# A change to a kernel

A Trainium2 kernel in raw Bass. Each change is traced through the code before it is run; then its result is given, and at the end why.

## The inputs

From the reference program:

~~~python
D_MODEL = 1024
BATCH = 1
SEQ = 256
DEPTH = 1
CHUNK = 64
N_META = 16
BLOCK = math.gcd(N_META, CHUNK)
N_MIXERS = 2
N_LAYERS_A = (DEPTH + N_MIXERS - 1) // N_MIXERS
N_LAYERS_B = DEPTH // N_MIXERS
EPS = 1e-6
D_FF = 2816
A_HEADS = 8
A_DK = D_MODEL // 2 // A_HEADS
A_DV = D_MODEL // A_HEADS
A_CONV = 4
A_QK = A_HEADS * A_DK
A_V = A_HEADS * A_DV
A_COLS = 2 * A_QK + 2 * A_V + 2 * A_HEADS
B_HEADS = 8
B_DK = 128
B_DV = D_MODEL // B_HEADS
B_F = B_HEADS * B_DK
B_I = B_HEADS * B_DV
B_COLS = 2 * B_F + 2 * B_I
DEPTH_2 = 2
HEAD_DIM = 64
N_ATT_HEADS = 8
ATT_WIDTH = N_ATT_HEADS * HEAD_DIM
N_CONV_GROUPS = 8
CONV_WIDTH = 512
MIX_WIDTH = ATT_WIDTH + CONV_WIDTH
IN_COLS = 4 * ATT_WIDTH + 4 * CONV_WIDTH
CONV_K = 3
DILATED_CONFIGS = ((128, 1), (512, 4), (2048, 16))
NUM_BUCKETS = 32
MAX_DISTANCE = 1024
Q_BLOCK = 128
_drawn_inputs = setup_inputs
def setup_inputs(seed=0):
    out = dict(first_inputs(seed))
    for name, value in second_inputs(seed + 1).items():
        if name != "x":
            out[name + "_2"] = value
    return out
def setup_inputs(seed=0):
    import zlib
    import numpy as np
    out = dict(_drawn_inputs(seed))
    spreads = {}
    factors = {'a_conv_b': 3.932, 'rel_bias_2': 3.425, 'post_norm_g_2': 4.11}
    for name, (base, spread) in spreads.items():
        noise = np.random.default_rng([zlib.crc32(name.encode()), seed]).standard_normal(out[name].shape)
        drawn = base * np.exp(spread * noise) if base else spread * noise
        out[name] = __import__('jax').numpy.asarray(drawn.astype(out[name].dtype))
    for name, factor in factors.items():
        out[name] = (out[name] * factor).astype(out[name].dtype)
    return out
~~~

## The kernel

This version passes the check below. Parts that the changes do not touch are left out, as marked.

~~~python
from contextlib import ExitStack
from functools import partial
import numpy as np
import concourse.bass as bass
from concourse import mybir
F32 = mybir.dt.float32
F32R = mybir.dt.float32r
ALU = mybir.AluOpType
ACT = mybir.ActivationFunctionType
AX_X = mybir.AxisListType.X
P = 128
D = 1024
KT = D // P
S = 256
NMETA = 16
T = S + NMETA
DFF = 2816
NF = DFF // P
NH = 8
EPS = 1e-6
NEG = -1.0e30
CH = 1024
NB_FFN = 2 * NF + NF
NB_A = 25 + 8
NB_L = 40
NCHUNK = 2 * NB_FFN + NB_A + 2 * NB_L
NADA = 48
V_NG = 0
V_CW = V_NG + 48
V_CB = V_CW + 32
V_BADA = V_CB + 8
V_PRE = V_BADA + 48
V_POST = V_PRE + 16
V_CW2 = V_POST + 16
V_C = V_CW2 + 24
V_GB = V_C + 8
NVEC = V_GB + 2
C_ID = 0
C_ONE = C_ID + 128
C_MASK = C_ONE + 128
C_E3 = C_MASK + 272
C_FOLD = C_E3 + 8
NCONST = C_FOLD + 128
def bucket_of(rel):
    n = np.abs(rel)
    nf = np.maximum(n, 1).astype(np.float32)
    large = 8 + (np.log(nf / np.float32(8)) / np.float32(np.log(1024 / 8)) * np.float32(8)).astype(np.int32)
    large = np.minimum(large, 15)
    return np.where(rel > 0, 16, 0) + np.where(n < 8, n, large)
def shape_constants():
# ... lines 51 to 54 left out
    c[:, C_MASK:C_MASK + 272] = np.where(p <= np.arange(272)[None, :], 0.0, NEG)
    for h in range(NH):
        c[h:72:32, C_E3 + h] = 1.0
    c[:, C_FOLD:C_FOLD + 128] = np.tile(np.eye(32), (4, 4))
# ... lines 59 to 66 left out
class Eng:
    def __init__(self, sem):
        self.sem, self.n, self.ops, self.seen = sem, 0, [], {}
    def wait(self, *marks):
        for m in marks:
            if m is not None and self.seen.get(id(m[0]), 0) < m[1]:
                self.seen[id(m[0])] = m[1]
                self.ops.append((None, m))
    def __call__(self, fn, *after):
        self.wait(*after)
        self.n += 1
        self.ops.append((fn, (self.sem, 1)))
        return (self.sem, self.n)
    def quiet(self, fn, *after):
        self.wait(*after)
        self.ops.append((fn, None))
    def dma(self, fn, mark, *after):
        self.wait(*after)
        self.ops.append((fn, (mark[0], 16)))
        return mark
    def replay(self, eng):
        for fn, m in self.ops:
            if fn is None:
                eng.wait_ge(m[0], m[1])
            elif m is None:
                fn()
            else:
                fn().then_inc(m[0], m[1])
def build(nc, xT, wst, wada, vec, cst, tab, rb, outT):
    ctx = ExitStack()
    with ctx:
        def sb(name, shape, dt=F32, c=ctx):
            return c.enter_context(nc.sbuf_tensor(name, shape, dt))
        def sem(name):
            return ctx.enter_context(nc.semaphore(name))
        NRAW, NW, NADR = 5, 5, 3
# ... lines 103 to 130 left out
        eps0 = sb("eps0", [P, 4])
        Bt = sb("Bt", [P, NH, 384])
        ps = ctx.enter_context(nc.psum_tensor("ps", [P, 8, 512], F32))
        se = {k: sem("s_" + k) for k in ("pe", "act", "dve", "pool")}
# ... lines 135 to 143 left out
        drt = nc.dram_tensor("bias_rows", [NH, 512], F32)
        m_x = []
        def load_x(q):
            m_x.extend(2 * [sp.dma(partial(nc.sync.dma_start, hT[:, 2 * q:2 * q + 2, :], xT[:, 2 * q:2 * q + 2, :]),
                                   (s_x[q], 16))])
# ... lines 149 to 151 left out
        def load():
            c = st["load"]
            st["load"] += 1
            m = (s_raw[c % NRAW], 16 * (c // NRAW + 1))
            landed[c] = sp.dma(partial(nc.sync.dma_start, raw[:, c % NRAW, :], wst[c]), m, freed.get(c - NRAW))
        def advance(upto):
            while st["split"] <= min(upto, NCHUNK - 1):
                c = st["split"]
                st["split"] += 1
                while st["load"] < min(c + NRAW, NCHUNK):
                    load()
                r, a, b = raw[:, c % NRAW, :], w1[:, c % NW, :], w2[:, c % NW, :]
                m = upper[c] = act(partial(nc.scalar.copy, a, r), landed[c], used.get(c - NW))
                split[c] = freed[c] = dve(partial(nc.vector.tensor_tensor, b, r, a.bitcast(F32), ALU.subtract),
                                          m, landed[c], used.get(c - NW))
        def chunk(ahead=NW - 1):
            c = st["use"]
            st["use"] += 1
            if ahead:
                advance(c + ahead)
            pe.wait(split[c])
            return c
        def done_chunk(c, mark):
            used[c] = mark
        free = {b: None for b in range(8)}
        rot = [0]
        def take():
            b = rot[0] % 4
            rot[0] += 1
            return b
        def tile_products(out, c, kt, x1, x2, first, last, mark):
            o = (kt % 8) * P
            a, b = w1[:, c % NW, o:o + P], w2[:, c % NW, o:o + P]
            pe.quiet(partial(nc.tensor.matmul, out, a, x1, start=first, stop=False))
            pe.quiet(partial(nc.tensor.matmul, out, a, x2, start=False, stop=False))
            f = partial(nc.tensor.matmul, out, b, x1, start=False, stop=last)
            return pe(f) if mark else pe.quiet(f)
        HB = 3
        ready = []
        def head(x1, x2, n, high, low, order=range(KT), hook=None, nb=HB):
            c_ = [chunk(0 if i else NW - 1) for i in range(nb)]
            b_ = [take() for _ in range(nb)]
            pe.wait(*[free[b] for b in b_])
            if high is um1:
                dense(6)
            order = list(order)
            for i, kt in enumerate(order[:KT - 1]):
# ... lines 199 to 202 left out
                for b, c in zip(b_, c_):
                    for w in (w1, w2):
                        pe.quiet(partial(nc.tensor.matmul, ps[:, b, 0:n], w[:, c % NW, o:o + P], x1[:, kt, :],
                                         start=i == 0 and w is w1, stop=False))
                pe.wait(low[kt])
                for b, c in zip(b_, c_):
                    pe.quiet(partial(nc.tensor.matmul, ps[:, b, 0:n], w1[:, c % NW, o:o + P], x2[:, kt, :],
                                     start=False, stop=False))
            if hook:
# ... lines 212 to 218 left out
        def block(x1, x2, n, mid=None, at=KT - 2, ahead=NW - 1):
            if ready:
                return ready.pop(0)
            b = take()
            c = chunk(ahead)
            pe.wait(free[b])
            for kt in range(KT):
                if mid and kt == at:
                    mid()
                m = tile_products(ps[:, b, 0:n], c, kt, x1[:, kt, :], x2[:, kt, :], kt == 0, kt == KT - 1,
                                  kt == KT - 1)
            done_chunk(c, m)
            return b, m
        def row_of_tiles(n_out, n_k, x1, x2, n, evac, after, paired=True):
# ... lines 233 to 239 left out
            for j in range(n_out):
                b = take()
                pe.wait(free[b])
                for kt in range(n_k):
                    if j == n_out - 1 and n == T and kt in (8, 12, 16):
                        first_boundary_sums(kt // 4 - 2)
                    elif j == n_out - 1 and n == S and kt == n_k // 2:
                        early_sums(n, paired)
                    pe.wait(after[kt] if j == 0 else None)
# ... lines 249 to 259 left out
        def ada_load():
            k = ad["load"]
            ad["load"] += 1
            adr = sb_adr[k // 24]
            ada_land[k] = sp.dma(partial(nc.sync.dma_start, adr[:, k % NADR, :], wada[k]),
                                 (s_ada[k % NADR], 16 * (k // NADR + 1)), ada_used.get(k - NADR))
# ... lines 266 to 278 left out
        def ada_fold(third, acc, tr):
            a = slice(1024 * third, 1024 * third + 1024)
            m = dve(partial(nc.vector.transpose, tr[:, a], acc[:, a]), acc_m[third])
            part_m[third] = dve(partial(nc.vector.tensor_reduce, part[:, 32 * third:32 * third + 32],
                                        tr[:, a].rearrange("p (c f) -> p c f", f=32), AX_X, ALU.add),
                                m, part_m.get("used"))
        def ada_sums(l):
            pe.wait(free[4], m_fold, *[part_m[t] for t in range(3)])
            m = pe(partial(nc.tensor.matmul, ps[:, 4, 256:352], cs[:, C_FOLD:C_FOLD + 128], part[:, :], start=True,
                           stop=True))
            part_m["used"] = m
            for a in range(4):
                p = slice(32 * a, 32 * a + 32)
                mm = dve(partial(nc.vector.tensor_tensor, mod[p, 24 * l:24 * l + 24], ps[p, 4, 256 + a:352:4],
                                 vc[p, V_BADA + 24 * l:V_BADA + 24 * l + 24], ALU.add), m, m_vec)
            free[4] = mod_m[l] = mm
        def warm(count):
            pe.wait(free[4], m_cst)
            for _ in range(count):
                pe.quiet(partial(nc.tensor.matmul, ps[:, 4, 0:128], ones, ones, start=True, stop=True))
        def dense(count):
            pe.wait(free[4], m_dz)
            for _ in range(count):
                pe.quiet(partial(nc.tensor.matmul, ps[:, 4, 0:256], dz[:, 0:128], dz[:, :], start=True, stop=True))
        mod_m, part_m = {}, {}
        sqr, sgr, hyr = [None] * 4, [None] * 2, [None] * 2
        state = {"sqi": 0}
        def tok_tiles(n):
            return [(0, 128), (128, 256)] + ([(256, 272)] if n == T else [])
        def sum_tiles(n):
            return [(16, 144), (144, 272), (0, 16)] if n == T else [(0, 128), (128, 256)]
        SUM_Y, SUM_G, SUM_C = (0, 2, 4), (1, 3, 5), (0, 1, 2)
        def column_sums(bank, src, n, w, cols, first, last, *after):
            pe.wait(*after, free[bank] if first else None)
            tt = sum_tiles(n)
            nw = w[1] - w[0]
            for j, (a, e) in enumerate(tt):
                f = partial(nc.tensor.matmul, ps[0:e - a, bank, cols[j]:cols[j] + nw], src[:, a:e],
                            wts[:, w[0]:w[1]], start=(first and j == 0), stop=last, skip_group_check=True)
                m = pe(f) if j == len(tt) - 1 else pe.quiet(f)
            return m
        W_ONE, W_TWO = (0, 1), (1, 2)
        late = []
        def evac_tile(src, n, off, k, gain, gw, after, paired):
            i, i2 = state["sqi"] % 4, state["sqi"] % 2
            state["sqi"] += 1
            h, y = hT[:, k, off:off + n], yg[:, k, 0:n]
# ... lines 326 to 328 left out
            if k == 0 and pooled:
                state["ya"] = act(partial(nc.scalar.activation, sqa[:, 0, 0:n], src, ACT.Square), after,
                                  state.get("early"))
                if paired:
                    state["ga"] = act(partial(nc.scalar.activation, sqa[:, 1, 0:n], src, ACT.Square, scale=gain))
            else:
                q = act(partial(nc.scalar.activation, sq[:, i, 0:n], src, ACT.Square), after, sqr[i])
            if not pooled:
                w = (W_MIX + 2 * k, W_MIX + 2 * k + 2)
                def row_sums():
                    sqr[i] = state["sum"] = column_sums(7, sq[:, i, :], n, w, SUM_Y, k == 0, last, q)
                if not last:
                    late.append(row_sums)
            elif 0 < k and not last:
                sqr[i] = state["ya"] = pool(partial(nc.gpsimd.tensor_tensor, sqa[:, 0, 0:n], sqa[:, 0, 0:n],
                                                    sq[:, i, 0:n], ALU.add), q, state["ya"])
                if paired:
                    q = act(partial(nc.scalar.activation, sqg[:, i2, 0:n], src, ACT.Square, scale=gain), sgr[i2])
                    sgr[i2] = state["ga"] = pool(partial(nc.gpsimd.tensor_tensor, sqa[:, 1, 0:n], sqa[:, 1, 0:n],
                                                         sqg[:, i2, 0:n], ALU.add), q, state["ga"])
            if not last:
                my = act(to_yg, after)
                if paired and k == 0:
                    state["ca"] = dve(partial(nc.vector.tensor_tensor, sqa[:, 2, 0:n], y, h, ALU.mult), my,
                                      state.get("early"))
                elif paired:
                    c = dve(partial(nc.vector.tensor_tensor, hyg[:, i2, 0:n], y, h, ALU.mult), my, hyr[i2])
                    hyr[i2] = state["ca"] = dve(partial(nc.vector.tensor_tensor, sqa[:, 2, 0:n], sqa[:, 2, 0:n],
                                                        hyg[:, i2, 0:n], ALU.add), c, state["ca"])
                return my
            c = None
# ... lines 360 to 362 left out
            else:
# ... lines 364 to 369 left out
                else:
                    row_sums()
                c = dve(partial(nc.vector.scalar_tensor_tensor, hyg[:, i2, 0:n], src, gain, h, ALU.mult,
                                ALU.mult), q, hyr[i2])
                hyr[i2] = state["sum_c"] = column_sums(5, hyg[:, i2, :], n, W_TWO, SUM_C, False, True, c)
            return act(to_yg, after, c)
        def early_sums(n, paired):
            while late:
                late.pop(0)()
            if "ya" in state:
                column_sums(7, sqa[:, 0, :], n, W_ONE, SUM_Y, True, False, state.pop("ya"))
                state["early"] = (pe.sem, pe.n)
                if paired:
                    state["early"] = column_sums(7, sqa[:, 1, :], n, W_ONE, SUM_G, False, False, state["ga"])
        def first_boundary_sums(part):
            if part == 0:
                state["early"] = column_sums(7, sqa[:, 0, :], T, W_ONE, SUM_Y, True, False, state.pop("ya"))
            elif part == 1:
                state["early"] = column_sums(7, sqa[:, 1, :], T, W_ONE, SUM_G, False, False, state["ga"])
            else:
                state["early"] = column_sums(5, sqa[:, 2, :], T, W_TWO, SUM_C, True, False, state["ca"])
        def spread(bank, n, col, m):
            for j, (a, e) in enumerate(sum_tiles(n)):
                mm = pe(partial(nc.tensor.transpose, ps[:, bank, a:e], col[0:e - a, j:j + 1].broadcast_to([e - a, P]),
                                cs[0:e - a, C_ID:C_ID + e - a]), m, free[bank])
            return mm
# ... lines 396 to 408 left out
        def rms_pair(n, eps_of=None):
# ... lines 410 to 433 left out
            r1 = spread(6, n, rst, m1)
            rows = [P, P, 16]
            dve.wait(mc, m1)
            for j in range(nt):
                p = rows[j]
                g, c = SUM_G[j], 6 + SUM_C[j]
                mt = dve(partial(nc.vector.scalar_tensor_tensor, sst[0:p, j:j + 1], sums[0:p, g:g + 1],
                                 rst[0:p, j:j + 1], sums[0:p, c:c + 1], ALU.mult, ALU.add))
            dve.wait(mt)
            for j in range(nt):
                p = rows[j]
                mt = dve(partial(nc.vector.scalar_tensor_tensor, msh[0:p, j:j + 1], sst[0:p, j:j + 1],
                                 rst[0:p, j:j + 1], msh[0:p, j:j + 1], ALU.mult, ALU.add), state.get("pow2"))
            mt = dve(partial(nc.vector.tensor_scalar, msh[:, 0:nt], msh[:, 0:nt], EPS, None, ALU.max), mt)
            m2 = state["pow2"] = pool(partial(nc.gpsimd.tensor_tensor, rst2[:, 0:nt], msh[:, 0:nt], eps3[:, 0:nt],
                                              ALU.pow), mt, state.get("bc2"))
            if n == T:
                bias_rows(1)
# ... lines 452 to 486 left out
            def scaled(k):
                if k < KT:
                    mul[k] = dve(partial(nc.vector.tensor_tensor, yg[:, k, 0:n], yg[:, k, 0:n], ps[:, 6, 0:n],
                                         ALU.mult), r1, ygm[k])
                    if k == KT - 1:
                        free[6] = mul[k]
            def added(k):
                if k < KT:
                    eng, e = (dve, nc.vector) if k in (0, 4) else (pool, nc.gpsimd)
                    res[k] = eng(partial(e.tensor_tensor, hT[:, k, off:off + n], hT[:, k, off:off + n],
                                         yg[:, k, 0:n], ALU.add), mul[k], hm[k])
            def step(k):
                if k == 0:
                    scaled(0)
                    added(0)
                scaled(k + 1)
                added(k + 1)
            normalise(n, off, gain, shift, r2, res, extra, step, 5)
            return [res[k] for k in range(KT)]
        def low(out, n):
            k, i, a, s = out.pop(0)
            if s is None:
                m = dve(partial(nc.vector.tensor_tensor, u2[:, k, 0:n], tmp[:, i, 0:n],
                                                        u1[:, k, 0:n].bitcast(F32), ALU.subtract), a)
            else:
                m = dve(partial(nc.vector.scalar_tensor_tensor, u2[:, k, 0:n], tmp[:, i, 0:n], s,
                                                               u1[:, k, 0:n].bitcast(F32), ALU.add,
                                                               ALU.subtract), a)
            tmpr[i] = m
            um[k] = m
        first, r0 = {}, tmp[:, 2, :]
        def first_input(k):
            g = vc[:, V_NG + k:V_NG + k + 1]
            um1[k] = act(partial(nc.scalar.mul, u1[:, k, :], hT[:, k, :], g), m_x[k], m_vec)
            um[k] = dve(partial(nc.vector.scalar_tensor_tensor, u2[:, k, :], hT[:, k, :], g,
                                u1[:, k, :].bitcast(F32), ALU.mult, ALU.subtract), um1[k], m_x[k], m_vec)
        first_pooled = 5
        def first_square(k):
# ... lines 525 to 529 left out
            if k < first_pooled:
                sqr[i] = first["acc"] = pool(partial(nc.gpsimd.tensor_tensor, sqa[:, 0, :], sqa[:, 0, :],
                                                     sq[:, i, :], ALU.add), q, first["acc"])
            elif k == first_pooled:
                first["sq"] = q
            else:
# ... lines 536 to 538 left out
        def first_sums():
            i = (KT - 1) % 4
            state["early"] = column_sums(7, sqa[:, 0, :], T, W_ONE, SUM_Y, True, False, first["acc"], m_wts)
            m = sqr[i] = column_sums(7, sq[:, i, :], T, W_ONE, SUM_Y, False, True, first["sq"])
            m = dve(partial(nc.vector.tensor_scalar, sst[:, 0:2], ps[:, 7, 0:4:2], EPS, None, ALU.add), m)
            m = dve(partial(nc.vector.tensor_scalar, sst[0:16, 2:3], ps[0:16, 7, 4:5], EPS, None, ALU.add))
            free[7] = m
            dve.wait(m)
            dve(partial(nc.vector.tensor_copy, msh[:, 0:3], sst[:, 0:3]))
            dve(partial(nc.vector.tensor_scalar, eps0[:, 0:3], sst[:, 0:3], EPS, None, ALU.mult))
            first["pow"] = state["pow"] = pool(partial(nc.gpsimd.tensor_tensor, rst[:, 0:3], sst[:, 0:3],
                                                       eps3[:, 0:3], ALU.pow), m, m_eps)
        def first_spread():
            m = state["bc"] = spread(6, T, rst, first["pow"])
            first["r"] = free[6] = dve(partial(nc.vector.tensor_copy, r0, ps[:, 6, 0:T]), m)
# ... lines 554 to 564 left out
        dve.wait(m_sst)
        m_th = act(partial(nc.scalar.activation, tmp[:, 0, 0:8], vc[:, V_C:V_C + 8], ACT.Tanh, scale=0.5), m_vec)
        m_t = dve(partial(nc.vector.scalar_tensor_tensor, tmp[:, 1, 0:8], tmp[:, 0, 0:8], 1.0, vc[:, V_C:V_C + 8],
                                                         ALU.add, ALU.mult), m_th, m_vec)
# ... lines 569 to 576 left out
        W_MIX = 6
        def gain_weight(c, g, n=1):
            dve(partial(nc.vector.scalar_tensor_tensor, wts[:, c + 1:c + 2 * n:2], g, 1.0 / D, g, ALU.mult, ALU.mult),
                (dve.sem, dve.n))
            return (c, c + 2)
# ... lines 582 to 600 left out
        def bias_rows(half):
            if half == 0:
                br_m["bank"] = take()
            b, a = br_m["bank"], slice(256 * half, 256 * half + 256)
            pe.wait(m_tb, m_rb, free[b])
            m = pe(partial(nc.tensor.matmul, ps[0:8, b, a], rbs[:, :], tb[:, a], start=True, stop=True,
                           skip_group_check=True))
            if half == 1:
                m = free[b] = act(partial(nc.scalar.copy, brow, ps[0:8, b, :]), m)
                dst = bass.AP(tensor=drt, offset=0, ap=[[512, NH], [1, 512]])
                br_m["d"] = sp.dma(partial(nc.sync.dma_start, dst, brow), (s_in[5], 16), m)
        def bias_tile(h, w):
            src = bass.AP(tensor=drt, offset=512 * h, ap=[[1, P], [1, 384]])
            return sp.dma(partial(nc.sync.dma_start, Bt[:, h, :], src), (s_in[5], 32 + 16 * h), w)
        br_m = {}
        def first_blocks(x1, x2):
            out = []
            def f(w, c, kt, x, **kw):
                return partial(nc.tensor.matmul, ps[:, b, 0:T], w[:, c % NW, kt * P:kt * P + P], x[:, kt, :], **kw)
            for c in range(2):
                st["use"] += 1
                b = take()
                if c:
                    advance(NW - 1)
# ... lines 625 to 642 left out
            def sums():
                pe.wait(m_cst)
                first_sums()
# ... lines 646 to 648 left out
        def ffn(n, gh_of, guard, hm, off, gw):
# ... lines 650 to 668 left out
            def finish():
                j, m = pend.pop(0)
                i = j % 2
                a = act(partial(nc.scalar.copy, h1[:, j, :], hf[:, i, :]), m)
                hmk[j] = hfr[i] = dve(partial(nc.vector.tensor_tensor, h2[:, j, :], hf[:, i, :],
                                                                 h1[:, j, :].bitcast(F32), ALU.subtract), a)
# ... lines 675 to 679 left out
            for j in range(NF):
                i = j % 2
                if j and (n == S or j % 3):
                    ada_step(acc)
                bg, mg = early.pop(0) if early else block(x1, x2, n)
                if n == S:
                    s = free[bg] = act(partial(nc.scalar.activation, si[:, i, :], ps[:, bg, 0:n], ACT.Silu), mg,
                                       hfr[i])
                bu, mu = early.pop(0) if early else block(x1, x2, n)
                if n == T:
                    z = free[bg] = dve(partial(nc.vector.tensor_tensor, zg[:, i, :], ps[:, bg, 0:n], r0, ALU.mult),
                                       mg, first["r"], sir[i])
                    s = sir[i] = act(partial(nc.scalar.activation, si[:, i, :], zg[:, i, :], ACT.Silu), z, hfr[i])
                m = free[bu] = dve(partial(nc.vector.tensor_tensor, hf[:, i, :], si[:, i, :], ps[:, bu, 0:n],
                                                                   ALU.mult), s, mu, hfr[i])
                pend.append((j, m))
                if len(pend) > 1:
                    finish()
            ustate["use"] = mu
            finish()
            act.wait(m_gh)
            def evac(j, b, mk):
                while j < 4 and 0 < ad["use"] % 24 < ((17, 20, 22, 24) if n == T else (22, 23, 24, 24))[j]:
                    ada_step(acc)
                if 3 <= j < 6:
                    ada_fold(j - 3, acc, sb_adr[-1].rearrange("p a c -> p (a c)"))
                if j == 6:
                    ada_sums(0 if n == T else 1)
                free[b] = ygm[j] = evac_tile(ps[:, b, 0:n], n, off, j, gh_of(j), gw, mk, True)
            ygm = {}
            row_of_tiles(KT, NF, h1, h2, n, evac, hmk)
            return ygm
        def add_back(n, off, ygm, hm):
            r = rms_broadcast(n)
            res, mul = {}, {}
            def add(k):
                eng, e = (pool, nc.gpsimd) if k in (1, 3, 5) else (dve, nc.vector)
                res[k] = eng(partial(e.tensor_tensor, hT[:, k, off:off + n], hT[:, k, off:off + n],
                                     yg[:, k, 0:n], ALU.add), mul[k], hm[k])
            for k in range(KT):
                mul[k] = dve(partial(nc.vector.tensor_tensor, yg[:, k, 0:n], yg[:, k, 0:n], ps[:, 6, 0:n],
                                     ALU.mult), r, ygm[k])
                if k:
                    add(k - 1)
            free[6] = mul[KT - 1]
            add(KT - 1)
            return [res[k] for k in range(KT)]
        def vg(i):
            return lambda k: vc[:, V_NG + 8 * i + k:V_NG + 8 * i + k + 1]
        hm = m_x
        ygm = ffn(T, lambda j: gh[:, j:j + 1], None, hm, 0, w_ffn[0])
        hm = add_and_normalise(T, 0, ygm, hm, vg(2), None, eps_of=eps0)
        m_G = {}
        ax = ExitStack()
        zp = sb("zp", [P, 2, T + 3], F32, ax)
        cv = sb("cv", [P, 2, T], F32, ax)
        qk = sb("qk", [P, 8, T], F32, ax)
        vT = sb("vT", [P, 2, T], F32, ax)
        Vs = sb("Vs", [P, 3, NH, 130], F32, ax)
        SW = sb("SW", [P, 4, 640], F32, ax)
        ytm = sb("ytm", [P, 2, 2, P], F32, ax)
        og = sb("og", [P, NH, S], F32, ax)
        y1 = sb("y1", [P, NH, S], F32R, ax)
        y2 = sb("y2", [P, NH, S], F32R, ax)
        g8 = sb("g8", [8, 6, T], F32, ax)
        rows = sb("rows", [8, 4, S], F32, ax)
        nM3 = sb("nM3", [72, S], F32R, ax)
        hi_ = sb("hi_", [8, S], F32R, ax)
        e3 = sb("e3", [72, 8], F32R, ax)
        acol = sb("acol", [P, 3, 8], F32, ax)
        emc = sb("emc", [P, 2, 8], F32, ax)
        den = sb("den", [P, 2, 4], F32, ax)
        ax.close()
        m_ffn = (pe.sem, pe.n)
        pe_done = m_ffn
        act.wait(pe_done)
        dve.wait(pe_done)
        x1, x2 = u1[:, :, :], u2[:, :, :]
        mz = dve(partial(nc.vector.memset, zp[:, :, 0:3], 0.0))
        act.wait((dve.sem, dve.n))
        pool.wait(pe_done, (act.sem, act.n), (dve.sem, dve.n))
        pool(partial(nc.gpsimd.memset, Vs[:, 2, :, :], 0.0))
        pool(partial(nc.gpsimd.memset, SW[:, :, 256:368], 0.0))
        m_pad = pool(partial(nc.gpsimd.memset, SW[:, :, 512:640], 0.0))
        m_pad = pool(partial(nc.gpsimd.memset, Vs[:, :, :, 128:129], 2.0), (pool.sem, pool.n))
        head(x1, x2, T, um1, um)
        b, m = block(x1, x2, T)
        gi, fx_, t1, t2, Fc, on = (g8[:, i, :] for i in range(6))
        m_gi = dve(partial(nc.vector.tensor_scalar, gi, ps[0:8, b, 0:T], vc[0:8, V_GB:V_GB + 1], None, ALU.add), m)
        m_f0 = free[b] = dve(partial(nc.vector.tensor_copy, fx_, ps[32:40, b, 0:T]), m)
        cw = lambda tap, j: vc[:, V_CW + 8 * tap + j:V_CW + 8 * tap + j + 1]
        zr = [None, None]
        cvr = [None, None]
        qkm = {}
        vr = [None, None]
        Vm = {}
        def v_transpose(h, mv):
            i = h % 2
            bt = take() if h == NH - 1 else 4 + i
            pe.wait(mv, free[bt])
            for j, (a, e) in enumerate(tok_tiles(T)):
                f = (partial(nc.tensor.transpose, ps[0:e - a, bt, 128 * j:128 * j + 128],
                                                               vT[:, i, a:e], ident))
                m = pe(f) if j == 2 else pe.quiet(f)
            vr[i] = m
            dve(partial(nc.vector.tensor_copy, Vs[:, 0:2, h, 0:128],
                                              ps[:, bt, 0:256].rearrange("p (j v) -> p j v", v=128)), m)
            free[bt] = Vm[h] = dve(partial(nc.vector.tensor_copy, Vs[0:16, 2, h, 0:128], ps[0:16, bt, 256:384]),
                                   m_pad)
        gm = {}
        def log_gates(stage):
            if stage == 0:
                m = dve(partial(nc.vector.tensor_scalar, fx_, fx_, vc[0:8, V_GB + 1:V_GB + 2], None, ALU.add), m_f0)
                gm["ab"] = act(partial(nc.scalar.activation, t1, fx_, ACT.Abs), m)
            elif stage == 1:
                m = act(partial(nc.scalar.activation, t2, t1, ACT.Exp, scale=-1.0), gm["ab"])
                gm["l"] = act(partial(nc.scalar.activation, t1, t2, ACT.Ln, bias=cs[0:8, C_ONE:C_ONE + 1]), m)
            elif stage == 2:
                m = dve(partial(nc.vector.scalar_tensor_tensor, t2, fx_, 0.0, t1, ALU.min, ALU.subtract), gm["l"])
                m_on = dve(partial(nc.vector.memset, on, 1.0))
                m = dve(partial(nc.vector.tensor_tensor_scan, Fc, on, t2, 0.0, ALU.mult, ALU.add), m, m_on)
                gm["a"] = m = dve(partial(nc.vector.tensor_tensor, t1, gi, Fc, ALU.subtract), m, m_gi)
                gm["M"] = dve(partial(nc.vector.tensor_tensor_scan, t2, on, t1, 0.0, ALU.mult, ALU.max), m)
            else:
                m = dve(partial(nc.vector.tensor_scalar, rows[:, 0, :], t2[:, 16:T], -1.0, None, ALU.mult), gm["M"])
                gm["m"] = dve(partial(nc.vector.tensor_tensor, rows[:, 1, :], Fc[:, 16:T], t2[:, 16:T], ALU.add))
                dve(partial(nc.vector.memset, nM3[:, :].bitcast(F32), 0.0))
                m = dve(partial(nc.vector.tensor_copy, nM3[0:8, :], rows[:, 0, :]), m, (dve.sem, dve.n))
                m = dve(partial(nc.vector.tensor_tensor, rows[:, 2, :], rows[:, 0, :], nM3[0:8, :].bitcast(F32),
                                ALU.subtract), m)
                dve(partial(nc.vector.tensor_copy, nM3[32:40, :], rows[:, 2, :]), m)
                m = dve(partial(nc.vector.tensor_copy, hi_[:, :], rows[:, 2, :]))
                m = dve(partial(nc.vector.tensor_tensor, nM3[64:72, :], rows[:, 2, :], hi_[:, :].bitcast(F32),
                                ALU.subtract), m)
                gm["nM"] = dve(partial(nc.vector.tensor_copy, e3[:, :], cs[0:72, C_E3:C_E3 + 8]), m, m_msk)
        pend_s, pend_v = [], []
        for j in range(8):
            i = j % 2
            b, m = block(x1, x2, T)
            z = act(partial(nc.scalar.copy, zp[:, i, 3:3 + T], ps[:, b, 0:T]), m, zr[i], mz)
            c = free[b] = act(partial(nc.scalar.mul, cv[:, i, :], ps[:, b, 0:T], cw(3, j)), m, cvr[i])
            for tap in range(3):
                c = dve(partial(nc.vector.scalar_tensor_tensor,
                    cv[:, i, :], zp[:, i, tap:tap + T], cw(tap, j), cv[:, i, :], ALU.mult, ALU.add), z, c)
            zr[i] = c
            b, m = block(x1, x2, T)
            if pend_v:
                v_transpose(*pend_v.pop())
            mv = free[b] = act(partial(nc.scalar.copy, vT[:, i, :], ps[:, b, 0:T]), m, vr[i])
            if 2 <= j < 6:
                log_gates(j - 2)
            qkm[j] = cvr[i] = act(partial(nc.scalar.activation, qk[:, j, :], cv[:, i, :], ACT.Silu,
                                          bias=vc[:, V_CB + j:V_CB + j + 1]), c)
            pend_v.append((j, mv))
            br_m["w"] = bias_tile(j, br_m["d"])
        m_a, m_nM = gm["a"], gm["nM"]
        ogm = {}
        def gate_block(h):
            b, m = block(x1[:, :, 16:T], x2[:, :, 16:T], S)
            ogm[h] = free[b] = act(partial(nc.scalar.activation, og[:, h, :], ps[:, b, 0:S], ACT.Tanh, scale=0.5), m)
        pe.wait(m_a, free[5], gm["m"])
        for j, (a, e) in enumerate(tok_tiles(T)):
            mt = pe(partial(nc.tensor.transpose, ps[0:e - a, 5, 8 * j:8 * j + 8], t1[:, a:e],
                            cs[0:8, C_ID:C_ID + 8]))
        for t in range(2):
            mt = pe(partial(nc.tensor.transpose, ps[:, 5, 32 + 8 * t:40 + 8 * t], rows[:, 1, 128 * t:128 * t + 128],
                            cs[0:8, C_ID:C_ID + 8]))
        dve(partial(nc.vector.tensor_copy, acol[:, 0:2, :], ps[:, 5, 0:16].rearrange("p (j h) -> p j h", h=8)), mt)
        m_ac = dve(partial(nc.vector.tensor_copy, acol[0:16, 2, :], ps[0:16, 5, 16:24]))
        m_em = free[5] = act(partial(nc.scalar.activation, emc[:, :, :],
                                     ps[:, 5, 32:48].rearrange("p (t h) -> p t h", h=8), ACT.Exp, scale=-1.0), m_ac)
        m_em = dve(partial(nc.vector.tensor_scalar, emc[:, :, :], emc[:, :, :], 2.0, None, ALU.mult), m_em)
        mk = cs[:, C_MASK:C_MASK + 272]
        COL = [(0, 0, 0, 256, 128), (368, 368, 112, 256, 128), (256, 624, 240, 256, 16)]
        swr, swm, yw, num, ytr = [None] * 4, {}, {}, {}, [None, None]
        dve.wait(m_msk)
        def weights(k):
            pe.wait(gm["nM"], free[4])
            for e in range(2):
                h = 2 * k + e
                mb = pe(partial(nc.tensor.matmul, ps[:, 4, S * e:S * e + S], e3[:, h:h + 1].broadcast_to([72, P]),
                                nM3[:, :], start=True, stop=True))
            pe.wait(free[5], free[7], qkm[k], qkm[4 + k])
            for j, (o, _, ta, te, np_) in enumerate(COL):
                for e in range(2):
                    hp, b = 64 * e, 5 + 2 * e
                    ms = pe(partial(nc.tensor.matmul, ps[0:np_, b, o:o + te - ta],
                                    qk[hp:hp + 64, 4 + k, 128 * j:128 * j + np_],
                                    qk[hp:hp + 64, k, 16 + ta:16 + te], start=True, stop=True))
            me = [None, None]
            for e in range(2):
                h, i = 2 * k + e, (2 * k + e) % 4
                for j, (_, c, ta, te, np_) in enumerate(COL):
                    mw = dve(partial(nc.vector.tensor_tensor, SW[0:np_, i, c:c + te - ta],
                                     ps[0:np_, 4, S * e + ta:S * e + te],
                                     mk[0:np_, 16 + ta - 128 * j:16 + te - 128 * j], ALU.add), mb, swr[i], m_pad)
                for j, (_, c, ta, te, np_) in enumerate(COL):
                    w = SW[0:np_, i, c:c + te - ta]
                    me[e] = act(partial(nc.scalar.activation, w, w, ACT.Exp, bias=acol[0:np_, j, h:h + 1]), mw, m_ac)
            free[4] = mw
            for e in range(2):
                h, i, b = 2 * k + e, (2 * k + e) % 4, 5 + 2 * e
                for j, (o, c, ta, te, np_) in enumerate(COL):
                    w = SW[0:np_, i, c:c + te - ta]
                    swm[h] = free[b] = dve(partial(nc.vector.scalar_tensor_tensor, w, ps[0:np_, b, o:o + te - ta],
                                                   0.125, w, ALU.mult, ALU.mult), ms, me[e])
        def sums_over_keys(h):
            i, i2, b = h % 4, h % 2, take()
            pe.wait(swm[h], Vm[h], free[b])
            for t, parts in enumerate(((0, 256), (128, 384, 512))):
                for j, c in enumerate(parts):
                    mn = pe(partial(nc.tensor.matmul, ps[:, b, 130 * t:130 * t + 129], SW[:, i, c:c + 128],
                                    Vs[:, j, h, 0:129], start=j == 0, stop=j == len(parts) - 1,
                                    skip_group_check=True))
            swr[i] = mn
            d = den[:, i2, 0:2]
            sums = ps[:, b, 128:260:130]
            m = dve(partial(nc.vector.tensor_tensor, d, sums, emc[:, :, h], ALU.max), mn, m_em)
            m = dve(partial(nc.vector.scalar_tensor_tensor, d, sums, -1.0, d, ALU.mult, ALU.max), m)
            m = dve(partial(nc.vector.reciprocal, den[:, i2, 2:4], d), m, ytr[i2])
            for t in range(2):
                m = act(partial(nc.scalar.mul, ytm[:, i2, t, :], ps[:, b, 130 * t:130 * t + 128],
                                den[:, i2, 2 + t:3 + t]), m, ytr[i2])
            num[h] = free[b] = m
        def output(h):
            i2 = h % 2
            pe.wait(num[h], free[6])
            for t in range(2):
                m = pe(partial(nc.tensor.transpose, ps[:, 6, 128 * t:128 * t + 128], ytm[:, i2, t, :], ident))
            ytr[i2] = m
            m = free[6] = dve(partial(nc.vector.scalar_tensor_tensor, og[:, h, :], og[:, h, :], 1.0, ps[:, 6, 0:S],
                                      ALU.add, ALU.mult), m, ogm[h])
            a = act(partial(nc.scalar.copy, y1[:, h, :], og[:, h, :]), m)
            pend_y.append((h, a))
            yw1[h] = a
            if len(pend_y) > 1:
                low_y()
        def low_y():
            h, a = pend_y.pop(0)
            yw[h] = dve(partial(nc.vector.tensor_tensor, y2[:, h, :], og[:, h, :], y1[:, h, :].bitcast(F32),
                                ALU.subtract), a)
        pend_y, yw1 = [], {}
        gate_block(0)
        weights(0)
        for h in range(NH):
            if h < NH - 1:
                gate_block(h + 1)
            if h == 0:
                v_transpose(*pend_v.pop())
            elif h < NH - 1:
                output(h - 1)
            sums_over_keys(h)
            if h % 2 == 0 and h < NH - 2:
                weights(h // 2 + 1)
        ustate["use"] = swr[3]
        ygm = {}
        def last_outputs(i):
            if i in (1, 3):
                output((6, 7)[i // 2])
            elif i == 4:
                low_y()
        def evac_mix(gain, ygm, paired=True):
            def evac(j, b, mk_):
                free[b] = ygm[j] = evac_tile(ps[:, b, 0:S], S, 16, j, gain(j), None, mk_, paired)
            return evac
        row_of_tiles(KT, KT, y1, y2, S, evac_mix(vg(3), ygm), (yw1, yw, range(KT), last_outputs))
        hm = add_and_normalise(S, 16, ygm, hm, vg(4), None)
        guard = (pe.sem, pe.n)
        ygm = ffn(S, lambda j: gh[:, 8 + j:9 + j], guard, hm, 16, w_ffn[1])
        def layer_gains(l):
            dve.wait(mod_m[l])
            m_G = dve(partial(nc.vector.scalar_tensor_tensor,
                G2[:, l, :], mod[:, 24 * l + 8:24 * l + 16], 1.0, vc[:, V_PRE + 8 * l:V_PRE + 8 * l + 8],
                ALU.add, ALU.mult))
            m_G = dve(partial(nc.vector.tensor_tensor,
                GP2[:, l, :], mod[:, 24 * l + 16:24 * l + 24], vc[:, V_POST + 8 * l:V_POST + 8 * l + 8], ALU.mult))
            if l == 0:
                gain_weight(W_MIX, GP2[:, l, :], KT)
            return m_G
        def layer(l, ygm, hm):
            hm = add_and_normalise(S, 16, ygm, hm, lambda k: G2[:, l, k:k + 1],
                                   lambda k: mod[:, 24 * l + k:24 * l + k + 1], m_G[l])
            if l == 0:
                m_G[1] = layer_gains(1)
            ygm = {}
            lx = ExitStack()
            qk = sb(f"qk{l}", [P, 8, S], F32, lx)
            Vt = sb(f"Vt{l}", [P, 2, 512], F32, lx)
            sg = sb(f"sg{l}", [P, 4, S], F32, lx)
            Sb = sb(f"Sb{l}", [P, 4, 2, S], F32, lx)
            PT = sb(f"PT{l}", [P, 2, 2, S], F32, lx)
            st_ = sb(f"st{l}", [P, 4, 6], F32, lx)
            at = sb(f"at{l}", [P, 2, S], F32, lx)
            cu = sb(f"cu{l}", [P, S + 2], F32, lx)
            cw_ = sb(f"cw{l}", [P, 5, S], F32, lx)
            m1 = sb(f"m1{l}", [P, 8, S], F32R, lx)
            m2 = sb(f"m2{l}", [P, 8, S], F32R, lx)
            lx.close()
            pool.wait((pe.sem, pe.n))
            g = (pe.sem, pe.n)
            act.wait(g)
            dve.wait(g)
            act.wait((dve.sem, dve.n))
            dve.wait((act.sem, act.n))
            x1, x2 = u1[:, :, 0:S], u2[:, :, 0:S]
            qm, ex, nrm, ptm, mx, mx1 = {}, {}, {}, {}, {}, {}
            head(x1, x2, S, um1, um, nb=4)
            for j in range(8):
                b, m = block(x1, x2, S)
                qm[j] = free[b] = act(partial(nc.scalar.copy, qk[:, j, :],
                                              ps[:, b, S - 1::-1] if j < 4 else ps[:, b, 0:S]), m)
            pe.wait(free[5], free[6])
            for c4 in range(4):
                c = chunk()
                for kk in range(2):
                    kt = 2 * c4 + kk
                    a, bw = w1[:, c % NW, 512 * kk:512 * kk + 512], w2[:, c % NW, 512 * kk:512 * kk + 512]
                    for tt in range(2):
                        for n_, (xx, ww) in enumerate(((x1, a), (x1, bw), (x2, a))):
                            f = (partial(nc.tensor.matmul,
                                ps[:, 5 + tt, :], xx[:, kt, 128 * tt:128 * tt + 128], ww,
                                start=kt == 0 and n_ == 0, stop=kt == 7 and n_ == 2))
# ... lines 1002 to 1008 left out
            def silu2(dst, b, m, w, wr=None):
                a = act(partial(nc.scalar.activation, w, ps[:, b, 0:S], ACT.Tanh, scale=0.5), m, wr)
                q = free[b] = dve(partial(nc.vector.scalar_tensor_tensor, dst, w, 1.0, ps[:, b, 0:S], ALU.add,
                                                                         ALU.mult), a)
                return q
            def scores(k):
                pe.wait(free[4], free[7], qm[k], qm[4 + k])
                for t in range(2):
                    for e in range(2):
                        hp, b = 64 * e, 4 + 3 * e
                        ms = pe(partial(nc.tensor.matmul, ps[:, b, S * t:S * t + S],
                                        qk[hp:hp + 64, k, 128 * t:128 * t + 128], qk[hp:hp + 64, 4 + k, :],
                                        start=True, stop=True))
                dve.wait(ms, br_m["w"])
                for e in range(2):
# ... lines 1024 to 1030 left out
                    for t in range(2):
                        x = act(partial(nc.scalar.activation, Sb[:, i, t, :], Sb[:, i, t, :], ACT.Exp,
                                        bias=st_[:, i, t:t + 1], accum_out=st_[:, i, 2 + t:3 + t]), m)
                    ex[h] = x
            def weights2(k):
                for h in (2 * k, 2 * k + 1):
                    i = h % 4
                    r_ = dve(partial(nc.vector.reciprocal, st_[:, i, 4:6], st_[:, i, 2:4]), ex[h])
                    for t in range(2):
                        nrm[h] = pool(partial(nc.gpsimd.tensor_scalar, Sb[:, i, t, :], Sb[:, i, t, :],
                                              st_[:, i, 4 + t:5 + t], None, ALU.mult), r_)
            def transposes(h):
                i = h % 4
                pe.wait(free[5], nrm[h])
                for j in range(2):
                    for t in range(2):
                        mt = pe(partial(nc.tensor.transpose,
                            ps[:, 5, S * j + 128 * t:S * j + 128 * t + 128], Sb[:, i, t, 128 * j:128 * j + 128],
                            ident))
                sbr[i] = mt
                ptm[h] = free[5] = act(partial(nc.scalar.copy, PT[:, h % 2, :, :],
                                                          ps[:, 5, :].rearrange("p (j q) -> p j q", q=S)),
                                   mt, ptr[h % 2])
            def values(k):
                pe.wait(ptm[2 * k], ptm[2 * k + 1], mV, free[6])
                for j in range(2):
                    for e in range(2):
                        h, hp = 2 * k + e, 64 * e
                        mo = pe(partial(nc.tensor.matmul, ps[hp:hp + 64, 6, 0:S], Vt[:, j, 64 * h:64 * h + 64],
                                        PT[:, e, j, :], start=j == 0, stop=j == 1, skip_group_check=True))
                ptr[0] = ptr[1] = mo
                dve.wait(mx.get(k - 2))
                m = free[6] = dve(partial(nc.vector.scalar_tensor_tensor,
                    at[:, k % 2, :], sg[:, k, :], 0.5, ps[:, 6, S - 1::-1], ALU.mult, ALU.mult), mo, sgm[k])
                todo.append(partial(split_mix, k, at[:, k % 2, :], m))
            def split_mix(k, src, m):
                a = act(partial(nc.scalar.copy, m1[:, k, :], src), m)
                mx1[k] = a
                mx[k] = pool(partial(nc.gpsimd.tensor_tensor, m2[:, k, :], src, m1[:, k, :].bitcast(F32),
                                     ALU.subtract), a)
                return mx[k]
# ... lines 1072 to 1075 left out
            def split_conv(j, m):
                cm["x"] = split_mix(4 + j, cw_[:, 2, :], m)
            wr = None
            for at_ in range(21):
# ... lines 1080 to 1088 left out
                while todo:
                    todo.pop(0)()
                if at_ == 20:
                    while todo:
                        todo.pop(0)()
                    break
                b, m = block(x1, x2, S)
# ... lines 1096 to 1100 left out
                if part == 0:
                    cm["u"] = free[b] = act(partial(nc.scalar.copy, cw_[:, 0, :], ps[:, b, 0:S]), m, cm.get("cu"))
                elif part == 1:
                    cm["cu"] = free[b] = dve(partial(nc.vector.tensor_tensor, cu[:, 1:S + 1], cw_[:, 0, :],
                                                     ps[:, b, 0:S], ALU.mult), m, cm["u"], cm.get("t"))
# ... lines 1106 to 1109 left out
                    cm["t"] = dve(partial(nc.vector.scalar_tensor_tensor, cw_[:, 1, :], cu[:, 2:S + 2], cwt(2),
                                          cw_[:, 1, :], ALU.mult, ALU.add), m)
                elif part == 2:
                    cm["b"] = free[b] = dve(partial(nc.vector.scalar_tensor_tensor, cw_[:, 2, :], cw_[:, 1, :], 0.5,
                                                    ps[:, b, 0:S], ALU.mult, ALU.mult), m, cm["t"], cm.get("x"))
# ... lines 1115 to 1133 left out
        with nc.Block() as blk:
            @blk.sync
            def _(e):
                sp.replay(e)
            @blk.tensor
            def _(e):
                pe.replay(e)
            @blk.vector
            def _(e):
                dve.replay(e)
            @blk.scalar
            def _(e):
                act.replay(e)
            @blk.gpsimd
            def _(e):
                pool.replay(e)
def kernel(x, meta_tokens, norm_gains, ffn_w_in, ffn_w_out, a_w_in, a_conv_w, a_conv_b, a_gate_b, a_w_out,
# ... lines 1151 to 1154 left out
    A = np.asarray
    def cols(w):
        w = A(w)
        n = w.shape[1] // P
        return w.reshape(KT, P, n, P).transpose(2, 1, 0, 3).reshape(n, P, CH)
    def tiles(w):
        w = A(w)
        k = w.shape[0] // P
        t = w.reshape(k, P, KT, P).transpose(2, 0, 1, 3).reshape(k * KT // 8, 8, P, P)
        return t.transpose(0, 2, 1, 3).reshape(-1, P, CH)
    def ffn_chunks(i):
        g = cols(A(ffn_w_in)[0, i])
        gu = np.stack([g[:NF], g[NF:]], 1).reshape(2 * NF, P, CH)
        return [gu, tiles(A(ffn_w_out)[0, i])]
# ... lines 1169 to 1186 left out
    def col(v):
        v = A(v)
        return v.reshape(-1, P).T
# ... lines 1190 to 1200 left out
    aps = [nc.dram_tensor(k, list(v.shape), F32, kind="ExternalInput").ap() for k, v in arrays.items()]
    out = nc.dram_tensor("outT", [P, KT, S], F32, kind="ExternalOutput").ap()
# ... lines 1203 to 1207 left out
~~~

## The check

Each version is built for the chip and then run in the instruction-level simulator with its race detector on. The run must end, and the outputs must be finite and agree with the reference within bounds. A version can fail by a data race, a semaphore race, a deadlock, NaN or inf, wrong values, a read of memory that it has not written, or a refusal by the build. The simulator fills memory that was never written with NaN and refuses most reads of bytes that still belong to an earlier tile.

## Change 1, to the kernel above

~~~diff
--- before.py
+++ after.py
@@ -737,7 +737,7 @@
         vT = sb("vT", [P, 2, T], F32, ax)
         Vs = sb("Vs", [P, 3, NH, 130], F32, ax)
         SW = sb("SW", [P, 4, 640], F32, ax)
-        ytm = sb("ytm", [P, 2, 2, P], F32, ax)
+        ytm = sb("ytm", [P, 3, 2, P], F32, ax)
         og = sb("og", [P, NH, S], F32, ax)
         y1 = sb("y1", [P, NH, S], F32R, ax)
         y2 = sb("y2", [P, NH, S], F32R, ax)
@@ -748,7 +748,7 @@
         e3 = sb("e3", [72, 8], F32R, ax)
         acol = sb("acol", [P, 3, 8], F32, ax)
         emc = sb("emc", [P, 2, 8], F32, ax)
-        den = sb("den", [P, 2, 4], F32, ax)
+        den = sb("den", [P, 3, 4], F32, ax)
         ax.close()
         m_ffn = (pe.sem, pe.n)
         pe_done = m_ffn
@@ -775,7 +775,7 @@
         Vm = {}
         def v_transpose(h, mv):
             i = h % 2
-            bt = take() if h == NH - 1 else 4 + i
+            bt = take() if h >= NH - 2 else 4 + i
             pe.wait(mv, free[bt])
             for j, (a, e) in enumerate(tok_tiles(T)):
                 f = (partial(nc.tensor.transpose, ps[0:e - a, bt, 128 * j:128 * j + 128],
@@ -837,21 +837,21 @@
         def gate_block(h):
             b, m = block(x1[:, :, 16:T], x2[:, :, 16:T], S)
             ogm[h] = free[b] = act(partial(nc.scalar.activation, og[:, h, :], ps[:, b, 0:S], ACT.Tanh, scale=0.5), m)
-        pe.wait(m_a, free[5], gm["m"])
+        pe.wait(m_a, free[6], gm["m"])
         for j, (a, e) in enumerate(tok_tiles(T)):
-            mt = pe(partial(nc.tensor.transpose, ps[0:e - a, 5, 8 * j:8 * j + 8], t1[:, a:e],
+            mt = pe(partial(nc.tensor.transpose, ps[0:e - a, 6, 8 * j:8 * j + 8], t1[:, a:e],
                             cs[0:8, C_ID:C_ID + 8]))
         for t in range(2):
-            mt = pe(partial(nc.tensor.transpose, ps[:, 5, 32 + 8 * t:40 + 8 * t], rows[:, 1, 128 * t:128 * t + 128],
+            mt = pe(partial(nc.tensor.transpose, ps[:, 6, 32 + 8 * t:40 + 8 * t], rows[:, 1, 128 * t:128 * t + 128],
                             cs[0:8, C_ID:C_ID + 8]))
-        dve(partial(nc.vector.tensor_copy, acol[:, 0:2, :], ps[:, 5, 0:16].rearrange("p (j h) -> p j h", h=8)), mt)
-        m_ac = dve(partial(nc.vector.tensor_copy, acol[0:16, 2, :], ps[0:16, 5, 16:24]))
-        m_em = free[5] = act(partial(nc.scalar.activation, emc[:, :, :],
-                                     ps[:, 5, 32:48].rearrange("p (t h) -> p t h", h=8), ACT.Exp, scale=-1.0), m_ac)
+        dve(partial(nc.vector.tensor_copy, acol[:, 0:2, :], ps[:, 6, 0:16].rearrange("p (j h) -> p j h", h=8)), mt)
+        m_ac = dve(partial(nc.vector.tensor_copy, acol[0:16, 2, :], ps[0:16, 6, 16:24]))
+        m_em = free[6] = act(partial(nc.scalar.activation, emc[:, :, :],
+                                     ps[:, 6, 32:48].rearrange("p (t h) -> p t h", h=8), ACT.Exp, scale=-1.0), m_ac)
         m_em = dve(partial(nc.vector.tensor_scalar, emc[:, :, :], emc[:, :, :], 2.0, None, ALU.mult), m_em)
         mk = cs[:, C_MASK:C_MASK + 272]
         COL = [(0, 0, 0, 256, 128), (368, 368, 112, 256, 128), (256, 624, 240, 256, 16)]
-        swr, swm, yw, num, ytr = [None] * 4, {}, {}, {}, [None, None]
+        swr, swm, yw, num, ytr = [None] * 4, {}, {}, {}, [None] * 3
         dve.wait(m_msk)
         def weights(k):
             pe.wait(gm["nM"], free[4])
@@ -884,7 +884,7 @@
                     swm[h] = free[b] = dve(partial(nc.vector.scalar_tensor_tensor, w, ps[0:np_, b, o:o + te - ta],
                                                    0.125, w, ALU.mult, ALU.mult), ms, me[e])
         def sums_over_keys(h):
-            i, i2, b = h % 4, h % 2, take()
+            i, i2, b = h % 4, h % 3, (take() if h < NH - 2 else 5 + 2 * (h % 2))
             pe.wait(swm[h], Vm[h], free[b])
             for t, parts in enumerate(((0, 256), (128, 384, 512))):
                 for j, c in enumerate(parts):
@@ -902,7 +902,7 @@
                                 den[:, i2, 2 + t:3 + t]), m, ytr[i2])
             num[h] = free[b] = m
         def output(h):
-            i2 = h % 2
+            i2 = h % 3
             pe.wait(num[h], free[6])
             for t in range(2):
                 m = pe(partial(nc.tensor.transpose, ps[:, 6, 128 * t:128 * t + 128], ytm[:, i2, t, :], ident))
@@ -921,22 +921,23 @@
         pend_y, yw1 = [], {}
         gate_block(0)
         weights(0)
+        gate_block(1)
+        v_transpose(*pend_v.pop())
         for h in range(NH):
-            if h < NH - 1:
-                gate_block(h + 1)
-            if h == 0:
-                v_transpose(*pend_v.pop())
-            elif h < NH - 1:
+            if h < NH - 2:
+                gate_block(h + 2)
+            if 0 < h < NH - 2:
                 output(h - 1)
             sums_over_keys(h)
             if h % 2 == 0 and h < NH - 2:
                 weights(h // 2 + 1)
+        output(NH - 3)
         ustate["use"] = swr[3]
         ygm = {}
         def last_outputs(i):
-            if i in (1, 3):
-                output((6, 7)[i // 2])
-            elif i == 4:
+            if i in (2, 4):
+                output(5 + i // 2)
+            elif i == 5:
                 low_y()
         def evac_mix(gain, ygm, paired=True):
             def evac(j, b, mk_):
~~~

### Trace

1. The diff, hunk by hunk.
 - `ytm` goes from 2 to 3 slots of `[2, P]` fp32 (+1024 bytes per partition). `den` goes from 2 to 3 slots of 4 (+16 bytes).
 - `v_transpose`: head 6 as well as head 7 takes a rotating bank 0-3; heads 0-5 keep banks 4 and 5.
 - The gate transposes, the `acol` copies and the `emc` Exp move from PSUM bank 5 to bank 6. `free[6]` replaces `free[5]` in the wait and the mark.
 - `ytr` has 3 entries.
 - `sums_over_keys`: `i2 = h % 3`; heads 6 and 7 use banks 5 and 7 and no `take()`.
 - `output`: `i2 = h % 3`.
 - The head loop: `gate_block(1)` and `v_transpose` of head 7 come before it, gates run two ahead, outputs 0-4 are inside, and `output(5)` follows it.
 - `last_outputs` acts at i = 2, 4, 5 instead of 1, 3, 4.

2. Space. The printed tensors of `ax` grow from 77,496 to 78,536 bytes. The fixed tensors of lines 103-130 and the ffn scratch of lines 650-668 are left out, so neither the total nor the other scope's peak can be formed. A growth of 1,040 bytes cannot be shown to overflow, but some risk remains. `ax` closes at once, so later scopes reuse its bytes. The printed guard `(pe.sem, pe.n)` is taken after the mixer; the ffn lines that use it are left out.

3. `v_transpose(6)`. At j=7 two `block` calls run, then `v_transpose(*pend_v.pop())` with h=6. Is the second block's bank, not yet evacuated, taken again? `b` was the latest take and `bt` is the next in the rotation mod 4, so they differ. The bank `bt` was last taken three or more takes earlier, and `pe.wait(mv, free[bt])` covers its evacuation. `ready` held three results from `head`, consumed by the gate block and the two blocks at j=0, so nothing unread sits in a bank. The two DVE copies read `bt`, and the second sets `free[bt] = Vm[6]`.

4. Bank 6 for the gates. Its printed previous user is `spread(6, ...)` in `rms_pair`, read by `scaled`, with `free[6] = mul[k]` at k=7. The PE waits for that. The first DVE copy waits on `mt`, the second follows in the same queue, and the ACT Exp waits on `m_ac`, so DVE and ACT do not share the bank. The Trainium skill's PSUM page says any two engines in one bank and quadrant at once collide, even for reads; the `m_ac` wait keeps them apart. The next writer is `output(0)`, whose `pe.wait(num[h], free[6])` includes the Exp mark.

5. The removed meaning of `free[5]`. `weights(0)` waits on `free[5]`, which is now `Vm[5]`, the copy out of bank 5 by `v_transpose(5)`. Did anything in `weights` rely on the old Exp mark? `acol` is guarded by `m_ac` on the ACT exponent. `emc` is guarded by `m_em` in the first DVE op of `sums_over_keys`. Banks 5 and 7 get scores after `free[5], free[7]`, and bank 4 after `free[4]`, now left by `v_transpose(4)`. No bare access results.

6. The head loop by hand.
 - Before: gate 0, weights 0 (heads 0, 1), gate 1, V of head 7.
 - h=0: gate 2, sums 0, weights 1 (heads 2, 3).
 - h=1: gate 3, output 0, sums 1.
 - h=2: gate 4, output 1, sums 2, weights 2 (slots 0, 1 again, after `swr[0]`, `swr[1]`).
 - h=4: gate 6, output 3, sums 4, weights 3 (slots 2, 3, after sums 2 and 3).
 - h=5: gate 7, output 4, sums 5.
 - h=6: sums 6. h=7: sums 7. Then output 5.
 Gates are still traced 0 to 7, so the weight chunks match. `ogm[h]` and `num[h]` exist before each `output(h)`. Every printed mark waited on belongs to an operation recorded earlier, so no cycle arises here.

7. `ytm` slots. Head 3 writes slot 0, last read by output 0, traced at h=1. Head 6 writes slot 0 after output 3, from h=4. Head 7 writes slot 1 after output 4, from h=5. Head 5's slot 2 is still unread during sums 6 and 7, and neither touches it. Two slots would clash here: head 7 would overwrite head 5. With three, `ytr[i2]` names the right PE read each time.

8. `den` slots. The first DVE write covers columns 0:2, whose earlier readers are DVE ops of three heads before. The read-after-write chain carries `m` at each op. The reciprocal writes columns 2:4 after `ytr[i2]`, and those PE transposes waited on `num`, the ACT mark of the previous readers. Closed by `m, ytr[i2]`.

9. Sums 6 and 7 in banks 5 and 7. `5 + 2 * (h % 2)` gives 5 and 7. In `weights(3)`, e=0 leaves `free[5] = swm[6]` and e=1 leaves `free[7] = swm[7]`, each the last of three DVE reads. `pe.wait(swm[h], Vm[h], free[b])` therefore waits for every read of the scores. No `weights` call follows. Columns 0:129 and 130:259 fit the bank; the t=0 group ends before the t=1 start clears the bits, so its sum survives as data.

10. Who writes banks 5 and 7 next? The row sums go through `column_sums(7, ..., k == 0, ...)`, which waits `free[bank] if first`. `free[7]` is by then the ACT mark of head 7's second multiply. The bank 5 opening call for this row lies in left-out lines of `evac_tile`; the printed `column_sums` gives any opening call with `first` the wait on `free[5]`. The DVE reads of the denominators precede those ACT multiplies through `m`. The new marks propagate.

11. Rotation phase. Head 6's V adds one take and sums 6, 7 drop two, a net shift of one. Does a fixed bank number depend on the phase? Printed fixed uses are banks 4-7 only, while the rotation stays in 0-3 with `free` per bank. Nothing printed names a rotating bank.

12. `last_outputs` in the output projection. After `output(5)`, `pend_y` holds head 5 alone, with low part 4 emitted, as before. i=2 gives `output(6)` and low part 5; i=4 gives `output(7)` and low part 6; i=5 emits low part 7. `head` needs `low[5]` at i=5 and `high[6]`, `low[6]` at i=6: available. Head 7 is the last tile, after the loop. The printed loop `order[:KT - 1]` has i = 0..6, so 5 occurs. The line calling the hook is among the left-out ones. `output` takes only bank 6, so the three banks held by `head` are untouched.

13. `ustate["use"] = swr[3]` is the PE mark of sums 7, later than gate 7's reads of `u1`, `u2`. The output projection reads `y1`, `y2` under `yw1`, `yw`. No stale reuse follows.

14. Legality. Transposes and matmuls target PSUM, copies are fp32 by DVE or ACT, and GpSimd gets no PSUM operand. The new `ytm` and `den` slots are written before their reads by sums 2 and 5.

15. Weighing. No printed access is left unordered. The riskiest new one is sums 6 and 7 in the score banks, closed by `pe.wait(swm[h], Vm[h], free[b])`; next is the three-slot `ytm`, closed by `ytr[i2]`. What remains is the unprinted space total and the hook call. The forecast is a pass.

Verdict before the run: it passes the check (chance of passing: 87 in 100).

### Result

The version passed the check. It also gave the right result on a Trainium2 chip.

## Why change 1 passed

A near version failed with a data race:

~~~text
RaceCondition: Single-core race (core 0)
WRITE(den) without proper synchronization with prior op READ(den) which is Activation instruction #272, but this WRITE is only synchronized with Activation instructions through #269.
Prior Instruction I-10220 : ACT Activation wait:S[s_dve]>=409 out=[dt.float32@ytm_set+256:[[512, 128], [1, 128]]] in=[dt.float32@ps_set+512:[[4096, 128], [1, 128]], 0, dt.float32@den_set+6:[[8, 128], [1, 1]], 0] func=ActivationFunctionType.Identity  update:S[s_act]++1
Current Instruction I-8396 : DVE Reciprocal wait:S[s_dve]>=414 out=[dt.float32@den_set+6:[[8, 128], [1, 2]]] in=[dt.float32@den_set+4:[[8, 128], [1, 2]]]  update:S[s_dve]++1
~~~

From that version to this one:

~~~diff
--- before.py
+++ after.py
@@ -738,5 +738,5 @@
         Vs = sb("Vs", [P, 3, NH, 130], F32, ax)
         SW = sb("SW", [P, 4, 640], F32, ax)
-        ytm = sb("ytm", [P, 2, 2, P], F32, ax)
+        ytm = sb("ytm", [P, 3, 2, P], F32, ax)
         og = sb("og", [P, NH, S], F32, ax)
         y1 = sb("y1", [P, NH, S], F32R, ax)
@@ -749,5 +749,5 @@
         acol = sb("acol", [P, 3, 8], F32, ax)
         emc = sb("emc", [P, 2, 8], F32, ax)
-        den = sb("den", [P, 2, 4], F32, ax)
+        den = sb("den", [P, 3, 4], F32, ax)
         ax.close()
         m_ffn = (pe.sem, pe.n)
@@ -852,5 +852,5 @@
         mk = cs[:, C_MASK:C_MASK + 272]
         COL = [(0, 0, 0, 256, 128), (368, 368, 112, 256, 128), (256, 624, 240, 256, 16)]
-        swr, swm, yw, num, ytr = [None] * 4, {}, {}, {}, [None, None]
+        swr, swm, yw, num, ytr = [None] * 4, {}, {}, {}, [None] * 3
         dve.wait(m_msk)
         def weights(k):
@@ -885,5 +885,5 @@
                                                    0.125, w, ALU.mult, ALU.mult), ms, me[e])
         def sums_over_keys(h):
-            i, i2, b = h % 4, h % 2, (take() if h < NH - 2 else 5 + 2 * (h % 2))
+            i, i2, b = h % 4, h % 3, (take() if h < NH - 2 else 5 + 2 * (h % 2))
             pe.wait(swm[h], Vm[h], free[b])
             for t, parts in enumerate(((0, 256), (128, 384, 512))):
@@ -903,5 +903,5 @@
             num[h] = free[b] = m
         def output(h):
-            i2 = h % 2
+            i2 = h % 3
             pe.wait(num[h], free[6])
             for t in range(2):
~~~

The easiest place to break is slot reuse in `sums_over_keys`. Gates and sums now run ahead of `output`: `output(5)` is traced after `sums_over_keys(7)`. With `i2, b = h % 3, ...`, head 7 uses slot 1, last used by head 4, whose `output(4)` came before `sums_over_keys(5)`. So `ytr[i2]` in the reciprocal's wait covers the ACT reads of `den`, because `output` waited on `num[h]`.

The near version has the same order but `h % 2`. Heads 5 and 7 share slot 1, and `ytr[1]` then names `output(3)`. The message fits: a Reciprocal writes `den_set+6` (slot 1, column 2), while an ACT multiply reads it, writing `ytm_set+256` (slot 1, t=0) from `ps_set+512` (bank 1). Head 7 uses bank 7, so the reader is likely head 5 and the writer head 7; the message does not name heads. Heads 1 and 3, and 3 and 5, are parted there by `output(1)` and `output(3)`, traced before the later sums.

`ytm` slot 1 is exposed in the same way: nothing orders head 7's ACT writes after the reads of `output(5)`, so head 5's data could be lost (not reported by the message). The rule comes from the message: a write must be synchronised with earlier reads of the same bytes. The schedule that meets it comes from the code.

The trace in hindsight. The forecast was right. Steps 7 and 8 decided it: step 7 names the two-slot clash of heads 5 and 7, and step 8 closes the `den` reads through `ytr[i2]`, the very pair type in the message. Recounted: 77,496 bytes plus 1,040 gives 78,536; banks 5 and 7 for heads 6 and 7; slots 0, 1 and 2 for heads 6, 7 and 5. Step 2 (space total and ffn scratch), step 3 (the results held in `ready`), step 10 (the opening call on bank 5) and step 12 (the hook call) rested on left-out lines. The pass settles the space and hook doubts for this version, and the chip run gave the right result too.

To carry over. When a change lets producers run further ahead of the consumer that frees a rotating buffer, list for each reuse which consumer mark is recorded at that point, and check that it names the last user of that slot, for small side buffers such as `den` as well as the large one.
